# A change to a kernel

A Trainium2 kernel in raw Bass. Each change is traced through the code before it is run; then its result is given, and at the end why.

## The inputs

From the reference program:

~~~python
D_MODEL = 1024
BATCH = 1
SEQ = 256
DEPTH = 1
HEAD_DIM = 64
FOX_HEADS = 8
MOBA_HEADS = 8
FOX_WIDTH = FOX_HEADS * HEAD_DIM
MOBA_WIDTH = MOBA_HEADS * HEAD_DIM
MIX_WIDTH = FOX_WIDTH + MOBA_WIDTH
IN_WIDTH = 4 * FOX_WIDTH + FOX_HEADS + 4 * MOBA_WIDTH
FOX_Q_BLOCK = 128
MOBA_BLOCK = 256
MOBA_TOPK = 3
MOBA_Q_CHUNK = 16
RMS_EPS = 1e-6
kernel_name = "hybrid_fox_moba_block"
_drawn_inputs = setup_inputs
def setup_inputs(seed: int = 0) -> dict:
    key = jax.random.key(seed)
    kx, k1, k2, k3, k4, k5 = jax.random.split(key, 6)
    x = jax.random.normal(kx, (BATCH, SEQ, D_MODEL), jnp.float32)
    norm_pre_g = 1.0 + 0.02 * jax.random.normal(k1, (DEPTH, D_MODEL), jnp.float32)
    w_in = jax.random.normal(k2, (DEPTH, D_MODEL, IN_WIDTH), jnp.float32) * D_MODEL ** -0.5
    fox_forget_b = jax.random.uniform(k3, (DEPTH, FOX_HEADS), jnp.float32, minval=1.0, maxval=5.0)
    w_out = jax.random.normal(k4, (DEPTH, MIX_WIDTH, D_MODEL), jnp.float32) * MIX_WIDTH ** -0.5
    norm_post_g = 1.0 + 0.02 * jax.random.normal(k5, (DEPTH, D_MODEL), jnp.float32)
    return {"x": x, "norm_pre_g": norm_pre_g, "w_in": w_in, "fox_forget_b": fox_forget_b,
            "w_out": w_out, "norm_post_g": norm_post_g}
def setup_inputs(seed=0):
    import zlib
    import numpy as np
    out = dict(_drawn_inputs(seed))
    spreads = {}
    factors = {}
    for name, (base, spread) in spreads.items():
        noise = np.random.default_rng([zlib.crc32(name.encode()), seed]).standard_normal(out[name].shape)
        drawn = base * np.exp(spread * noise) if base else spread * noise
        out[name] = __import__('jax').numpy.asarray(drawn.astype(out[name].dtype))
    for name, factor in factors.items():
        out[name] = (out[name] * factor).astype(out[name].dtype)
    return out
~~~

## The kernel

This version passes the check below. Parts that the changes do not touch are left out, as marked.

~~~python
from contextlib import ExitStack
import concourse.bass as bass
from concourse import mybir
F32 = mybir.dt.float32
F32R = mybir.dt.float32r
ALU = mybir.AluOpType
ACT = mybir.ActivationFunctionType
P = 128
SEQ = 256
D_MODEL = 1024
HEAD_DIM = 64
HEADS = 8
KT = D_MODEL // P
# ... lines 14 to 19 stand in the diff
V_WIDTH = D_MODEL + HEADS
V_PITCH = 1056
V_GROUPS = ((0, HALF), (HALF, HALF + SEQ), (HALF + SEQ, V_WIDTH))
PIECES = (((0, SEQ), (SEQ, HALF), (HALF, HALF + SEQ), (HALF + SEQ, V_WIDTH)), ((0, HALF), (HALF, V_WIDTH)),
          ((0, HALF), (HALF, V_WIDTH)))
PIECED = len(PIECES)
PIECES_BEFORE = (0, 3, 4)
G_UNITS, QK_UNITS = PAIRS, 2 * PAIRS
UNITS = V_UNITS + G_UNITS + QK_UNITS
QK_0 = V_UNITS + G_UNITS
RING = 4
OUT_OWN = 4
OUT_BEHIND = (V_UNITS + 3, V_UNITS + 5, V_UNITS + 11, V_UNITS + 13)
EPS = 1e-6
SCALE = HEAD_DIM ** -0.5
MASKED = -1e32
PARTS = ("hi", "lo")
X_LOADS = ((0, 1), (1, 2), (2, 3), (3, 4), (4, 6), (6, 8))
WARM_UP = 8
N_CONST = 2
PASSES = ((0, 0), (0, 1), (1, 0))
V_PASSES = ((0, 0), (1, 0), (0, 1))
NB = P + SEQ
def hybrid_layer(nc, xt, x, g_pre, w_units, w_f, f_bias, w_out, g_post, out):
    ctx = ExitStack()
    def sb(name, shape, dt=F32):
# ... lines 46 to 51 stand in the diff
        h32 = sb("h32", [P, KT, SEQ])
        h = [sb(f"h_{n}", [P, KT, SEQ], F32R) for n in PARTS]
        squares = sb("squares", [P, KT, SEQ])
        gpre_col = sb("gpre_col", [P, KT])
        gpost_row = sb("gpost_row", [P, D_MODEL])
        wf = sb("wf", [P, KT, HEADS])
# ... lines 58 to 113 stand in the diff
        s_gpost_in, s_xnat_in = sem("gpost_in"), sem("x_nat_in")
        s_raw_in = [sem(f"raw_in{s}") for s in range(RING)]
        s_piece_in = [sem(f"first_piece_{c}_in") for c in range(3)]
        s_wf_in, s_wf = sem("w_f_in"), sem("forget_columns")
        s_raw_out_in = [sem(f"raw_out_in{s}") for s in range(2)]
        s_hi, s_lo = sem("unit_hi"), sem("unit_lo")
        s_piece_hi, s_piece_lo = sem("unit_piece_hi"), sem("unit_piece_lo")
        s_used = sem("unit_used")
        s_ohi, s_olo = sem("out_unit_hi"), sem("out_unit_lo")
        s_pool, s_dve = sem("pool_chain"), sem("dve_chain")
        s_ones, s_const = sem("ones"), sem("constants")
# ... lines 125 to 132 left out
        s_h32, s_hhi, s_hlo = sem("h32_ready"), sem("h_hi"), sem("h_lo")
        s_vhi, s_vlo = sem("v_hi"), sem("v_lo")
        s_gmul, s_gate = sem("gate_products"), sem("gates_ready")
        s_qhi, s_qlo = sem("q_hi"), sem("q_lo")
        s_khi, s_klo = sem("k_hi"), sem("k_lo")
        s_qk = sem("scores_ready")
        s_bias = sem("bias_ready")
        s_logits = sem("logits_ready")
        s_exp = sem("exp_done")
        s_inv, s_norm = sem("row_inv_ready"), sem("probs_normed")
        s_pt = sem("probs_transposed")
        s_pthi, s_ptlo = sem("pt_hi"), sem("pt_lo")
        s_pv = sem("pv_ready")
        s_ycross, s_ysum = sem("y_cross_ready"), sem("y_sum_ready")
        s_y, s_yhi, s_ylo = sem("y_ready"), sem("y_hi"), sem("y_lo")
# ... lines 148 to 156 left out
        def _(sp):
# ... lines 158 to 169 left out
            load_values(0, HALF, D_MODEL, s_raw_in[0])
            load_x(1)
            load_values(1, 0, HALF, s_piece_in[2])
            load_values(1, HALF, D_MODEL, s_raw_in[1])
            for u in range(2, RING):
                load_x(u)
                load_values(u, 0, D_MODEL, s_raw_in[u])
            def load_unit(r, s):
                sp.wait_ge(s_lo, r * RING + s + 1 - RING)
                sp.dma_start(raw[:, s, 0:UNIT], w_units[r * RING + s]).then_inc(s_raw_in[s], 16)
# ... lines 180 to 186 stand in the diff
                else:
                    t = u - len(X_LOADS)
                    sp.dma_start(x_rows[:, t, :], x[:, t, :]).then_inc(s_xrows_in[t], 16)
                sp.wait_ge(s_lo, u + 1 - RING)
                load_values(u, 0, D_MODEL, s_raw_in[u % RING])
            sp.dma_start(fb_row[:, :], f_bias.rearrange("h o -> o h").to_broadcast((P, HEADS))).then_inc(s_fb_in, 16)
            for u in range(V_UNITS, QK_0 + 2 * RING):
# ... lines 194 to 200 stand in the diff
                        load_unit(u // RING, u % RING)
# ... lines 202 to 207 stand in the diff
                sp.wait_ge(s_fin[t][c], 1)
                sp.dma_start(out[t, :, c * HALF:(c + 1) * HALF],
                             x_nat[:, t, c * HALF:(c + 1) * HALF]).then_inc(s_stored, 16)
            sp.wait_ge(s_last, 1)
            sp.dma_start(out[1, :, HALF + SEQ:], x_nat[:, 1, HALF + SEQ:]).then_inc(s_stored, 16)
            sp.wait_ge(s_stored, 16 * (2 * TT + 1))
        @block.gpsimd
        def _(pool):
            done = [0]
            def link(ins):
# ... lines 218 to 220 left out
            def forget_columns(u):
                if u >= RING:
                    pool.wait_ge(s_lo, u + 1 - RING)
                pool.tensor_copy(raw[:, u % RING, D_MODEL:V_WIDTH], wf[:, u, :]).then_inc(s_wf, 1)
            pool.memset(ones[:, :], 1.0).then_inc(s_ones, 1)
            link(pool.memset(ident[:, :], 0.0))
            pool.affine_select(out=ident[:, :], in_=ident[:, :], compare_op=ALU.not_equal, fill=1.0,
                               base=0, pattern=[[-1, P]], channel_multiplier=1).then_inc(s_const, 1)
            pool.memset(ones_row, 1.0).then_inc(s_const, 1)
            pool.wait_ge(s_wf_in, 16)
            for u in range(RING):
                forget_columns(u)
# ... lines 233 to 241 stand in the diff
                                   base=base, pattern=[[-1, m.shape[1]]], channel_multiplier=1).then_inc(s_pool, 1)
# ... lines 243 to 283 stand in the diff
            pool.wait_ge(s_yscaled_last, 1)
            pool.tensor_tensor(x_nat[:, 1, HALF + SEQ:], x_nat[:, 1, HALF + SEQ:], y_post[:, 1, HALF + SEQ:],
                               ALU.add).then_inc(s_last, 1)
        @block.scalar
        def _(act):
            def unit_high(s, n, used=None, width=UNIT):
# ... lines 290 to 292 left out
                if used is not None:
                    act.wait_ge(s_used, used)
# ... lines 295 to 301 stand in the diff
            act.dma_start(wf[:, :, :], w_f).then_inc(s_wf_in, 16)
            act.wait_ge(s_g_in, 16)
# ... lines 304 to 306 left out
            def x_high(j):
                nc.scalar.activation(xg[0][:, j, :], x_t[:, j, :], ACT.Copy,
                                     scale=gpre_col[:, j:j + 1]).then_inc(s_xghi, 1)
            for c, (lo, hi) in enumerate(X_LOADS):
# ... lines 311 to 357 left out
            for n in range(2):
                unit_high(n, 64, V_UNITS + 1 + n)
                part = slice(n * KT // 2, (n + 1) * KT // 2)
                act.wait_ge(s_h32, (n + 1) * KT // 2)
                nc.scalar.activation(h[0][:, part, :], h32[:, part, :], ACT.Copy).then_inc(s_hhi, 1)
# ... lines 363 to 365 left out
            act.dma_start(decay_dram, decay_row).then_inc(s_decay_st, 16)
            unit_high(3, 64, V_UNITS + 4)
            unit_high(0, 80, V_UNITS + 5)
# ... lines 369 to 399 stand in the diff
            def next_high(u):
                unit_high(u % RING, 16 * (u // RING + 1), u + 1 - RING)
            def query_unit(i):
                return QK_0 + 2 * i
            def key_unit(i):
                return QK_0 + 2 * i + 1
# ... lines 406 to 442 stand in the diff
                act.wait_ge(s_group, n + 1)
                nc.scalar.activation(junk[:, t, cols], group, ACT.Square, accum_out=out_sq[:, n:n + 1]).then_inc(s_osq, 1)
                if cols.stop == D_MODEL:
                    act.wait_ge(s_oms, t + 1)
                    act.wait_ge(s_osq, n + 1)
                    nc.scalar.activation(root[:, t:t + 1], out_sq[:, n:n + 1], ACT.Sqrt, bias=ms[:, t:t + 1],
                                         scale=1.0 / D_MODEL).then_inc(s_oroot, 1)
                if n == 2:
                    act.wait_ge(s_ypost, 2)
                    act.wait_ge(s_rstd, 2)
                    nc.scalar.activation(y_post[:, 0, HALF:], y_post[:, 0, HALF:], ACT.Copy,
                                         scale=rstd[:, 0:1]).then_inc(s_yscaled, 1)
# ... lines 455 to 461 left out
        def _(dve):
# ... lines 463 to 516 left out
            def value_low(n, t, c):
                dve.wait_ge(s_vhi, n)
                lo, hi = V_GROUPS[c][0], min(V_GROUPS[c][1], D_MODEL)
                heads = slice(lo // HEAD_DIM, hi // HEAD_DIM)
                nc.vector.scalar_tensor_tensor(out=v[:, t, heads, 1, :],
                                               in0=v_banks[t][c][:, 0:hi - lo].rearrange("p (n d) -> p n d", d=HEAD_DIM),
                                               scalar=rstd[:, t:t + 1], in1=v[:, t, heads, 0, :].bitcast(F32),
                                               op0=ALU.mult, op1=ALU.subtract).then_inc(s_vlo, 1)
            def gate_product(u):
                dve.wait_ge(s_used, u + 1)
                nc.vector.tensor_tensor(gate[:, u - V_UNITS, :], bank[u % 2][:, 0:SEQ], rrow[:, :],
                                        ALU.mult).then_inc(s_gmul, 1)
            def normed_low(n):
                dve.wait_ge(s_hhi, n + 1)
                part = slice(n * KT // 2, (n + 1) * KT // 2)
                nc.vector.tensor_tensor(h[1][:, part, :], h32[:, part, :], h[0][:, part, :].bitcast(F32),
# ... lines 533 to 539 stand in the diff
            value_low(2, 0, 1)
# ... lines 541 to 543 left out
            for t in range(TT):
                last = nc.vector.scalar_tensor_tensor(out=z[:, t, :], in0=v_banks[t][2][:, SEQ:SEQ + HEADS],
                                                      scalar=rstd[:, t:t + 1], in1=fb_row[:, :],
                                                      op0=ALU.mult, op1=ALU.add)
            link(last)
            link(nc.vector.tensor_scalar(size, z, -1.0, None, ALU.mult))
# ... lines 550 to 567 left out
            out_unit_low(0)
# ... lines 569 to 575 left out
            normed_low(1)
# ... lines 577 to 666 stand in the diff
            def times_g(n):
                t, cols, group = out_groups[n]
                dve.wait_ge(s_osq, n + 1)
                kept = group if n == 3 else y_post[:, t, cols]
                nc.vector.tensor_tensor(kept, group, gpost_row[:, cols], ALU.mult).then_inc(s_ypost, 1)
            def out_rstd(t, groups):
                r, half, m = newton[:, 0, t:t + 1], newton[:, 1, t:t + 1], ms[:, t:t + 1]
                for n in groups[:-1]:
                    dve.wait_ge(s_osq, n + 1)
                    if n == groups[0]:
                        ins = nc.vector.tensor_scalar(m, out_sq[:, n:n + 1], 1.0 / D_MODEL, EPS, ALU.mult, ALU.add)
# ... lines 678 to 711 left out
        def _(pe):
# ... lines 713 to 773 left out
            def column_unit(dst, s, x_parts, halfway=None):
                last = products(dst[:, 0:SEQ], lambda a, j: w[a][:, s, j * P:(j + 1) * P],
                                lambda b, j: x_parts[b][:, j, :], KT, halfway)
                last.then_inc(s_used, 1)
# ... lines 778 to 787 left out
            for t in range(TT):
                last = nc.tensor.transpose(f_ps[0:HEADS, t * P:(t + 1) * P], forget[:, 2, t, :], ident[:, :])
            last.then_inc(s_ftr, 1)
            with pe.Fori(V_UNITS // RING + 1, QK_0 // RING) as r:
# ... lines 792 to 858 stand in the diff
                    for a, b in PASSES:
                        wide = wo[b][:, p, cols] if p < OUT_OWN else w[b][:, p - OUT_OWN, cols]
                        last = nc.tensor.matmul(dst, y[a][:, p, t * P:(t + 1) * P], wide,
# ... lines 862 to 894 stand in the diff
    import concourse.bacc as bacc
# ... lines 896 to 898 left out
    group = HEADS * HEAD_DIM
    names = ["qa", "ka", "va", "ga", "fa", "qb", "kb", "vb", "gb"]
    widths = [group] * 4 + [HEADS] + [group] * 4
# ... lines 902 to 931 left out
~~~

## The check

Each version is built for the chip and then run in the instruction-level simulator with its race detector on. The run must end, and the outputs must be finite and agree with the reference within bounds. A version can fail by a data race, a semaphore race, a deadlock, NaN or inf, wrong values, a read of memory that it has not written, or a refusal by the build. The simulator fills memory that was never written with NaN and refuses most reads of bytes that still belong to an earlier tile.

## Change 1, to the kernel above

~~~diff
--- before.py
+++ after.py
@@ -14,6 +14,7 @@
 TT = SEQ // P
 PAIRS = 2 * HEADS // 2
 FOX_PAIRS = HEADS // 2
+QUADS = PAIRS // 2
 HALF = D_MODEL // 2
 UNIT = 1024
 V_UNITS = KT
@@ -46,6 +47,8 @@
         return ctx.enter_context(nc.sbuf_tensor(name, shape, dt))
     def sem(name):
         return ctx.enter_context(nc.semaphore(name))
+    def slope(n):
+        return 2.0 ** (-8.0 * (n + 1) / HEADS)
     with ctx:
         x_t = sb("x_t", [P, KT, SEQ])
         xg = [sb(f"xg_{n}", [P, KT, SEQ], F32R) for n in PARTS]
@@ -58,56 +61,58 @@
         row_ssq = sb("row_ssq", [P, HEADS])
         raw = sb("raw", [P, RING, V_PITCH])
         w = [sb(f"w_{n}", [P, RING, V_PITCH], F32R) for n in PARTS]
-        raw_out = sb("raw_out", [P, 2, UNIT])
         wo = [sb(f"wo_{n}", [P, OUT_OWN, D_MODEL], F32R) for n in PARTS]
         v = sb("v", [P, TT, 2 * HEADS, 2, HEAD_DIM], F32R)
-        q = [sb(f"q_{n}", [P, 2, SEQ], F32R) for n in PARTS]
-        k = [sb(f"k_{n}", [P, SEQ], F32R) for n in PARTS]
-        bias = sb("bias", [P, 2, SEQ])
-        logits = sb("logits", [P, 2, NB])
-        probs = sb("probs", [P, 2, NB])
-        p_t0 = [sb(f"p_t0_{n}", [P, 2, SEQ], F32R) for n in PARTS]
-        p_t1 = [sb(f"p_t1_{n}", [P, 2, P], F32R) for n in PARTS]
+        q = [sb(f"q_{n}", [P, 4, SEQ], F32R) for n in PARTS]
+        k = [sb(f"k_{n}", [P, 2, SEQ], F32R) for n in PARTS]
+        bias = sb("bias", [P, 4, P])
+        probs = sb("probs", [P, 4, NB])
+        p_t0 = [sb(f"p_t0_{n}", [P, 4, SEQ], F32R) for n in PARTS]
+        p_t1 = [sb(f"p_t1_{n}", [P, 4, P], F32R) for n in PARTS]
         gate = sb("gate", [P, PAIRS, SEQ])
-        y_cross = sb("y_cross", [P, SEQ])
-        y_sum = sb("y_sum", [P, SEQ])
-        y32 = sb("y32", [P, SEQ])
+        y_parts = sb("y_parts", [P, 4, SEQ])
         ident = sb("ident", [P, P])
         ones = sb("ones", [P, P])
         causal = sb("causal", [P, P])
         dist = sb("dist", [P, SEQ])
-        slope_col = sb("slope_col", [P, HEADS])
+        q_scale = sb("q_scale", [P, PAIRS - FOX_PAIRS])
         rrow = sb("rrow", [P, SEQ])
         ms = sb("ms", [P, TT])
         root = sb("root", [P, TT])
         rstd = sb("rstd", [P, TT])
         newton = sb("newton", [P, 2, TT])
-        neg_max = sb("neg_max", [P, 4])
-        row_sum = sb("row_sum", [P, 4])
-        row_inv = sb("row_inv", [P, 4])
+        neg_max = sb("neg_max", [P, 8])
+        row_sum = sb("row_sum", [P, 8])
+        row_inv = sb("row_inv", [P, 8])
         out_sq = sb("out_sq", [P, 5])
         fb_row = sb("fb_row", [P, HEADS])
         forget = sb("forget", [P, 4, TT, HEADS])
         y = xg
-        diag = bias[:, 0, 0:SEQ].rearrange("p (t n) -> p t n", t=TT)
+        diag = bias[:, 0:TT, :]
+        y32, y_cross = y_parts[:, 0:2, :], y_parts[:, 2:4, :]
+        raw_out = [y_parts[:, :, :].rearrange("p a n -> p (a n)"), gpost_row[:, :]]
         decay = squares
         x_nat = x_t[:, :, :].rearrange("p a b -> p (a b)").rearrange("p (t d) -> p t d", t=TT)
-        decay_row = logits[0:HEADS, 0, 0:SEQ]
-        ones_row = probs[0:HEADS, 0, 0:SEQ]
+        decay_row = probs[0:HEADS, 0, 0:SEQ]
+        ones_row = probs[0:HEADS, 1, 0:SEQ]
         junk = squares[:, :, :].rearrange("p a b -> p (a b)").rearrange("p (t d) -> p t d", t=TT)
         x_rows = h32[:, :, :].rearrange("p a b -> p (a b)").rearrange("p (t d) -> p t d", t=TT)
         y_post = x_rows
         decay_dram = nc.dram_tensor("decay_rows_scratch", (HEADS, SEQ), F32, kind="Internal").ap()
-        bank = [ctx.enter_context(nc.psum_tensor(f"bank{b}", [P, HALF], F32)) for b in range(8)]
+        unit_banks = [ctx.enter_context(nc.psum_tensor(f"bank{b}", [P, HALF], F32)) for b in range(2)]
+        s_banks = ctx.enter_context(nc.psum_tensor("score_banks", [P, 4, HALF], F32))
+        t_banks = ctx.enter_context(nc.psum_tensor("value_banks", [P, 2, HALF], F32))
+        bank = ([b[:, :] for b in unit_banks] + [s_banks[:, a, :] for a in range(4)] + [t_banks[:, n, :] for n in range(2)])
         v_banks = [[bank[2 + len(V_GROUPS) * t + c] for c in range(len(V_GROUPS))] for t in range(TT)]
         warm_ps, rrow_ps, f_ps = bank[0], bank[1], bank[2]
-        s_ps = [bank[2 + a][:, 0:NB] for a in range(2)]
-        pt0_ps = bank[4][:, :].rearrange("p (a n) -> p a n", a=2)
-        pt1_ps = bank[5][:, 0:2 * P].rearrange("p (a n) -> p a n", a=2)
-        pv_ps = bank[6][:, :].rearrange("p (a n) -> p a n", a=2)
-        out_groups = [(0, slice(0, HALF), bank[7][:, :]), (0, slice(HALF, D_MODEL), bank[0][:, :]),
-                      (1, slice(0, HALF), bank[1][:, :]), (1, slice(HALF, HALF + SEQ), bank[2][:, 0:SEQ]),
-                      (1, slice(HALF + SEQ, D_MODEL), bank[3][:, 0:SEQ])]
+        s_ps = s_banks[:, :, 0:NB]
+        t_ps = t_banks[:, :, :].rearrange("p n (a c) -> p n a c", a=2)
+        q_bank = (0, 0, 0, 0, 0, 1, 1, 0)
+        k_bank = (1, 1, 1, 1, 0, 0, 1, 1)
+        pt1_ps = [bank[b][:, :].rearrange("p (a n) -> p a n", a=4) for b in (1, 0, 0, 3)]
+        out_groups = [(0, slice(0, HALF), bank[1][:, :]), (0, slice(HALF, D_MODEL), bank[2][:, :]),
+                      (1, slice(0, HALF), bank[0][:, :]), (1, slice(HALF, HALF + SEQ), bank[4][:, 0:SEQ]),
+                      (1, slice(HALF + SEQ, D_MODEL), bank[5][:, 0:SEQ])]
         head_rows = [slice(0, HEAD_DIM), slice(HEAD_DIM, P)]
         s_g_in, s_fb_in = sem("g_pre_in"), sem("f_bias_in")
         s_x_in = [sem(f"x_in{c}") for c in range(len(X_LOADS))]
@@ -180,7 +185,7 @@
             def load_out_unit(j):
                 if j > 1:
                     sp.wait_ge(s_olo, j - 1)
-                sp.dma_start(raw_out[:, j % 2, :], w_out[j]).then_inc(s_raw_out_in[j % 2], 16)
+                sp.dma_start(raw_out[j % 2], w_out[j]).then_inc(s_raw_out_in[j % 2], 16)
             for u in range(RING, V_UNITS):
                 if u < len(X_LOADS):
                     load_x(u)
@@ -194,7 +199,6 @@
                 load_unit(u // RING, u % RING)
                 if u in OUT_BEHIND:
                     load_out_unit(OUT_BEHIND.index(u))
-            sp.dma_start(gpost_row[:, :], g_post[0:1, :].to_broadcast((P, D_MODEL))).then_inc(s_gpost_in, 16)
             for i in range(1, PAIRS + 1):
                 for u in range(QK_0 + 6 + 2 * i, QK_0 + 8 + 2 * i):
                     if u < UNITS:
@@ -202,6 +206,8 @@
                     elif u < UNITS + RING:
                         sp.wait_ge(s_lo, u + 1 - RING)
                         sp.dma_start(raw[:, u % RING, 0:UNIT], w_out[OUT_OWN + u - UNITS]).then_inc(s_raw_in[u % RING], 16)
+            sp.wait_ge(s_olo, OUT_OWN)
+            sp.dma_start(gpost_row[:, :], g_post[0:1, :].to_broadcast((P, D_MODEL))).then_inc(s_gpost_in, 16)
             sp.wait_ge(s_h32, KT)
             sp.dma_start(x_nat, x).then_inc(s_xnat_in, 16)
             for t, c in ((0, 0), (0, 1), (1, 0)):
@@ -233,9 +239,13 @@
             pool.memset(causal[:, :], 0.0).then_inc(s_pool, 1)
             pool.iota(dist[:, :], pattern=[[1, SEQ]], base=-P, channel_multiplier=-1,
                       allow_small_or_imprecise_dtypes=True).then_inc(s_pool, 1)
-            for n in range(HEADS):
-                pool.memset(slope_col[:, n:n + 1], 2.0 ** (-8.0 * (n + 1) / HEADS) / SCALE).then_inc(s_pool, 1)
-            done[0] += 2 + HEADS
+            for n in range(1, HEADS, 2):
+                pool.memset(q_scale[:, n // 2:n // 2 + 1], SCALE / slope(n)).then_inc(s_pool, 1)
+            done[0] += 2 + HEADS // 2
+            pool.wait_ge(s_pool, done[0])
+            for n in range(0, HEADS, 2):
+                pool.memset(q_scale[head_rows[0], n // 2:n // 2 + 1], SCALE / slope(n)).then_inc(s_pool, 1)
+            done[0] += HEADS // 2
             pool.wait_ge(s_pool, done[0])
             for m, base in ((causal, 0), (dist, P)):
                 pool.affine_select(out=m[:, :], in_=m[:, :], compare_op=ALU.is_ge, fill=MASKED,
@@ -243,41 +253,44 @@
                 done[0] += 1
             for u in range(RING, V_UNITS):
                 forget_columns(u)
+            pool.wait_ge(s_pool, done[0])
             def fox_bias(i):
                 heads, mask = slice(2 * i, 2 * i + 2), causal[:, :].unsqueeze(1).to_broadcast((P, 2, P))
-                pool.tensor_tensor(bias[:, :, 0:P], decay[:, heads, 0:P], mask, ALU.add).then_inc(s_bias, 1)
+                own = slice(2 * (i % 2), 2 * (i % 2) + 2)
+                pool.tensor_tensor(bias[:, own, :], decay[:, heads, 0:P], mask, ALU.add).then_inc(s_bias, 1)
                 pool.tensor_tensor(decay[:, heads, P:SEQ], decay[:, heads, P:SEQ], mask, ALU.add).then_inc(s_bias, 1)
-            def moba_bias(i):
-                n = 2 * i - HEADS
-                slopes = slope_col[:, n:n + 2].unsqueeze(2).to_broadcast((P, 2, P))
-                for lo, hi in ((0, P), (P, SEQ)):
-                    pool.tensor_tensor(bias[:, :, lo:hi], dist[:, lo:hi].unsqueeze(1).to_broadcast((P, 2, P)),
-                                       slopes, ALU.mult).then_inc(s_bias, 1)
             def norm_probs(i):
                 pool.wait_ge(s_inv, i + 1)
+                b = i % 2
                 for t, (lo, hi) in enumerate(((0, P), (P, NB))):
-                    pool.tensor_tensor(probs[:, :, lo:hi], probs[:, :, lo:hi],
-                                       row_inv[:, t::2].unsqueeze(2).to_broadcast((P, 2, hi - lo)),
+                    own = probs[:, 2 * b:2 * b + 2, lo:hi]
+                    pool.tensor_tensor(own, own, row_inv[:, 4 * b + t:4 * b + 4:2].unsqueeze(2).to_broadcast((P, 2, hi - lo)),
                                        ALU.mult).then_inc(s_norm, 1)
-            def y_low(i):
-                pool.wait_ge(s_yhi, i + 1)
-                pool.tensor_tensor(y[1][:, i, :], y32[:, :], y[0][:, i, :].bitcast(F32), ALU.subtract).then_inc(s_ylo, 1)
-            pool.wait_ge(s_pool, done[0])
+            def y_low(d):
+                pool.wait_ge(s_yhi, d + 1)
+                pool.tensor_tensor(y[1][:, 2 * d:2 * d + 2, :], y32[:, :, :], y[0][:, 2 * d:2 * d + 2, :].bitcast(F32),
+                                   ALU.subtract).then_inc(s_ylo, 1)
             pool.wait_ge(s_decay_in, 16)
             fox_bias(0)
+            fox_bias(1)
+            norm_probs(0)
             pool.wait_ge(s_logits, 4)
-            norm_probs(0)
-            fox_bias(1)
-            for i in range(2, PAIRS):
-                norm_probs(i - 1)
-                pool.wait_ge(s_logits, 4 * i)
-                if i < FOX_PAIRS:
-                    fox_bias(i)
-                else:
-                    moba_bias(i)
-                y_low(i - 2)
-            norm_probs(PAIRS - 1)
-            y_low(PAIRS - 2)
+            fox_bias(2)
+            norm_probs(1)
+            pool.wait_ge(s_logits, 8)
+            fox_bias(3)
+            norm_probs(2)
+            norm_probs(3)
+            y_low(0)
+            norm_probs(4)
+            norm_probs(5)
+            y_low(1)
+            norm_probs(6)
+            norm_probs(7)
+            y_low(2)
+            pool.wait_ge(s_yhi, QUADS)
+            pool.tensor_tensor(y[1][:, PAIRS - 2, :], y32[:, 0, :], y[0][:, PAIRS - 2, :].bitcast(F32),
+                               ALU.subtract).then_inc(s_ylo, 1)
             pool.wait_ge(s_xnat_in, 16)
             pool.wait_ge(s_yscaled, 1)
             pool.tensor_tensor(x_nat[:, 0, HALF:], x_nat[:, 0, HALF:], y_post[:, 0, HALF:], ALU.add).then_inc(s_fin[0][1], 1)
@@ -295,7 +308,7 @@
                 nc.scalar.activation(w[0][:, s, 0:width], raw[:, s, 0:width], ACT.Copy).then_inc(s_hi, 1)
             def out_unit_high(j):
                 act.wait_ge(s_raw_out_in[j % 2], 16 * (j // 2 + 1))
-                nc.scalar.activation(wo[0][:, j, :], raw_out[:, j % 2, :], ACT.Copy).then_inc(s_ohi, 1)
+                nc.scalar.activation(wo[0][:, j, :], raw_out[j % 2], ACT.Copy).then_inc(s_ohi, 1)
             act.dma_start(gpre_col[:, :], g_pre).then_inc(s_g_in, 16)
             act.wait_ge(s_ones, 1)
             nc.scalar.activation(root[:, 0:1], ones[:, 0:1], ACT.Sqrt).then_inc(s_table, 1)
@@ -369,31 +382,39 @@
             act.wait_ge(s_decay_st, 16)
             act.dma_start(decay[:, :, :], decay_dram.partition_broadcast(P)).then_inc(s_decay_in, 16)
             unit_high(1, 80, V_UNITS + 6)
-            def probs_high(i):
-                act.wait_ge(s_pt, i + 1)
-                nc.scalar.activation(p_t0[0][:, :, :], pt0_ps, ACT.Copy).then_inc(s_pthi, 1)
-                nc.scalar.activation(p_t1[0][:, :, :], pt1_ps, ACT.Copy).then_inc(s_pthi, 1)
+            def probs_high(d):
+                for n in range(2):
+                    act.wait_ge(s_pt, 2 * d + 1 + n)
+                    nc.scalar.activation(p_t0[0][:, 2 * n:2 * n + 2, :], t_ps[:, n, :, :], ACT.Copy).then_inc(s_pthi, 1)
+                nc.scalar.activation(p_t1[0][:, :, :], pt1_ps[d], ACT.Copy).then_inc(s_pthi, 1)
             def exps(i):
                 for a in range(2):
                     act.wait_ge(s_logits, 4 * i + 2 * a + 2)
                     for t, (lo, hi) in enumerate(((0, P), (P, NB))):
-                        c = 2 * a + t
-                        nc.scalar.activation(probs[:, a, lo:hi], logits[:, a, lo:hi], ACT.Exp,
-                                             bias=neg_max[:, c:c + 1], scale=-1.0,
+                        own, c = probs[:, 2 * (i % 2) + a, lo:hi], 4 * (i % 2) + 2 * a + t
+                        nc.scalar.activation(own, own, ACT.Exp, bias=neg_max[:, c:c + 1], scale=-1.0,
                                              accum_out=row_sum[:, c:c + 1]).then_inc(s_exp, 1)
-            def y_high(i):
-                act.wait_ge(s_y, i + 1)
-                nc.scalar.activation(y[0][:, i, :], y32[:, :], ACT.Copy).then_inc(s_yhi, 1)
-            def cross_rows(i):
-                act.wait_ge(s_pv, i + 1)
+            def cross_rows(d):
+                act.wait_ge(s_pv, 2 * d + 2)
                 for a, own in enumerate(head_rows):
-                    nc.scalar.activation(y_cross[own, :], pv_ps[head_rows[1], a, :], ACT.Copy).then_inc(s_ycross, 1)
-            def query_high(i, b):
+                    nc.scalar.activation(y_cross[own, :, :], t_ps[head_rows[1 - a], :, a, :], ACT.Copy).then_inc(s_ycross, 1)
+            def y_high(d):
+                act.wait_ge(s_y, d + 1)
+                nc.scalar.activation(y[0][:, 2 * d:2 * d + 2, :], y32[:, :, :], ACT.Copy).then_inc(s_yhi, 1)
+            def last_cross_rows(n):
+                act.wait_ge(s_pv, PAIRS - 1 + n)
+                for a, own in enumerate(head_rows):
+                    nc.scalar.activation(y_cross[own, n, :], t_ps[head_rows[1 - a], n, a, :], ACT.Copy).then_inc(s_ycross, 1)
+            def last_y_high(n):
+                act.wait_ge(s_y, QUADS + n)
+                nc.scalar.activation(y[0][:, PAIRS - 2 + n, :], y32[:, n, :], ACT.Copy).then_inc(s_yhi, 1)
+            def query_high(i):
                 act.wait_ge(s_used, QK_0 + 1 + 2 * i)
-                nc.scalar.activation(q[0][:, b, :], bank[0][:, 0:SEQ], ACT.Copy).then_inc(s_qhi, 1)
+                scale = 1.0 if i < FOX_PAIRS else q_scale[:, i - FOX_PAIRS:i - FOX_PAIRS + 1]
+                nc.scalar.activation(q[0][:, i % 4, :], bank[q_bank[i]][:, 0:SEQ], ACT.Copy, scale=scale).then_inc(s_qhi, 1)
             def key_high(i):
                 act.wait_ge(s_used, QK_0 + 2 + 2 * i)
-                nc.scalar.activation(k[0][:, :], bank[1][:, 0:SEQ], ACT.Copy).then_inc(s_khi, 1)
+                nc.scalar.activation(k[0][:, i % 2, :], bank[k_bank[i]][:, 0:SEQ], ACT.Copy).then_inc(s_khi, 1)
             def gates_silu():
                 act.wait_ge(s_gmul, PAIRS)
                 nc.scalar.activation(gate[:, :, :], gate[:, :, :], ACT.Silu).then_inc(s_gate, 1)
@@ -406,37 +427,53 @@
             act.wait_ge(s_const, N_CONST)
             next_high(query_unit(1))
             gates_silu()
-            query_high(0, 0)
+            query_high(0)
             next_high(key_unit(1))
             out_unit_high(2)
             key_high(0)
             next_high(query_unit(2))
             nc.scalar.activation(out_sq[:, 0:1], rstd[:, 0:1], ACT.Exp).then_inc(s_table, 1)
-            query_high(1, 1)
+            query_high(1)
             out_unit_high(3)
+            next_high(key_unit(2))
+            key_high(1)
+            next_high(query_unit(3))
+            query_high(2)
+            next_high(key_unit(3))
+            next_high(query_unit(4))
             exps(0)
-            key_high(1)
-            next_high(key_unit(2))
-            next_high(query_unit(3))
-            for i in range(2, PAIRS):
-                query_high(i, i % 2)
-                probs_high(i - 2)
-                next_high(key_unit(i + 1))
-                if i > 2:
-                    y_high(i - 3)
-                exps(i - 1)
-                key_high(i)
-                next_high(query_unit(i + 2))
-                cross_rows(i - 2)
-            y_high(PAIRS - 3)
-            probs_high(PAIRS - 2)
-            next_high(key_unit(PAIRS + 1))
+            key_high(2)
+            exps(1)
+            next_high(key_unit(4))
+            query_high(3)
+            next_high(query_unit(5))
+            key_high(3)
+            next_high(key_unit(5))
+            act.wait_ge(s_olo, OUT_OWN)
+            for d in range(1, QUADS - 1):
+                query_high(2 * d + 2)
+                probs_high(d - 1)
+                next_high(query_unit(2 * d + 4))
+                exps(2 * d)
+                key_high(2 * d + 2)
+                exps(2 * d + 1)
+                next_high(key_unit(2 * d + 4))
+                query_high(2 * d + 3)
+                cross_rows(d - 1)
+                next_high(query_unit(2 * d + 5))
+                key_high(2 * d + 3)
+                y_high(d - 1)
+                next_high(key_unit(2 * d + 5))
+            probs_high(QUADS - 2)
+            exps(PAIRS - 2)
             exps(PAIRS - 1)
-            cross_rows(PAIRS - 2)
-            y_high(PAIRS - 2)
-            probs_high(PAIRS - 1)
-            cross_rows(PAIRS - 1)
-            y_high(PAIRS - 1)
+            cross_rows(QUADS - 2)
+            y_high(QUADS - 2)
+            probs_high(QUADS - 1)
+            for n in range(2):
+                last_cross_rows(n)
+            for n in range(2):
+                last_y_high(n)
             nc.scalar.activation(junk[:, 0, 0:1], rstd[:, 0:1], ACT.Sqrt).then_inc(s_table, 1)
             act.wait_ge(s_table, 3)
             for n, (t, cols, group) in enumerate(out_groups):
@@ -533,7 +570,7 @@
                                         ALU.subtract).then_inc(s_hlo, 1)
             def out_unit_low(j):
                 dve.wait_ge(s_ohi, j + 1)
-                nc.vector.tensor_tensor(wo[1][:, j, :], raw_out[:, j % 2, :], wo[0][:, j, :].bitcast(F32),
+                nc.vector.tensor_tensor(wo[1][:, j, :], raw_out[j % 2], wo[0][:, j, :].bitcast(F32),
                                         ALU.subtract).then_inc(s_olo, 1)
             gate_product(V_UNITS)
             value_low(1, 0, 0)
@@ -577,90 +614,125 @@
             unit_low(1, 18)
             gate_product(V_UNITS + 7)
             out_unit_low(1)
-            def probs_low(i, n):
-                dst, src = ((p_t0, pt0_ps), (p_t1, pt1_ps))[n]
-                dve.wait_ge(s_pthi, 2 * i + n + 1)
-                nc.vector.tensor_tensor(dst[1][:, :, :], src, dst[0][:, :, :].bitcast(F32),
+            def probs_low(d, n):
+                dst, src = ((p_t0[1][:, 2 * n:2 * n + 2, :], p_t0[0][:, 2 * n:2 * n + 2, :]) if n < 2 else
+                            (p_t1[1][:, :, :], p_t1[0][:, :, :]))
+                dve.wait_ge(s_pthi, 3 * d + n + 1)
+                nc.vector.tensor_tensor(dst, t_ps[:, n, :, :] if n < 2 else pt1_ps[d], src.bitcast(F32),
                                         ALU.subtract).then_inc(s_ptlo, 1)
             def row_logits(i):
                 dve.wait_ge(s_qk, i + 1)
-                dve.wait_ge(s_bias, 2 * i + 2)
+                if i < FOX_PAIRS:
+                    dve.wait_ge(s_bias, 2 * i + 2)
                 for a in range(2):
+                    n = 2 * (i % 2) + a
                     if i < FOX_PAIRS:
-                        biases = bias[:, a, 0:P], decay[:, 2 * i + a, :]
+                        biases, scale = (bias[:, n, :], decay[:, 2 * i + a, :]), SCALE
                     else:
-                        biases = bias[:, a, P:SEQ], bias[:, a, :]
+                        biases, scale = (dist[:, P:SEQ], dist[:, :]), slope(2 * (i - FOX_PAIRS) + a)
                     for t, (lo, hi) in enumerate(((0, P), (P, NB))):
-                        c = 2 * a + t
-                        nc.vector.tensor_tensor_reduce(out=logits[:, a, lo:hi], in0=s_ps[a][:, lo:hi], in1=biases[t],
-                                                       scale=-SCALE, scalar=3.0e38, op0=ALU.add, op1=ALU.min,
+                        c = 2 * n + t
+                        nc.vector.tensor_tensor_reduce(out=probs[:, n, lo:hi], in0=s_ps[:, n, lo:hi], in1=biases[t],
+                                                       scale=-scale, scalar=3.0e38, op0=ALU.add, op1=ALU.min,
                                                        accum_out=neg_max[:, c:c + 1]).then_inc(s_logits, 1)
             def row_inverses(i):
                 dve.wait_ge(s_exp, 4 * i + 4)
-                nc.vector.reciprocal(row_inv[:, :], row_sum[:, :]).then_inc(s_inv, 1)
-            def query_low(i, b):
+                own = slice(4 * (i % 2), 4 * (i % 2) + 4)
+                nc.vector.reciprocal(row_inv[:, own], row_sum[:, own]).then_inc(s_inv, 1)
+            def query_low(i):
                 dve.wait_ge(s_qhi, i + 1)
-                nc.vector.tensor_tensor(q[1][:, b, :], bank[0][:, 0:SEQ], q[0][:, b, :].bitcast(F32),
-                                        ALU.subtract).then_inc(s_qlo, 1)
+                high = q[0][:, i % 4, :].bitcast(F32)
+                if i < FOX_PAIRS:
+                    ins = nc.vector.tensor_tensor(q[1][:, i % 4, :], bank[q_bank[i]][:, 0:SEQ], high, ALU.subtract)
+                else:
+                    ins = nc.vector.scalar_tensor_tensor(out=q[1][:, i % 4, :], in0=bank[q_bank[i]][:, 0:SEQ],
+                                                         scalar=q_scale[:, i - FOX_PAIRS:i - FOX_PAIRS + 1], in1=high,
+                                                         op0=ALU.mult, op1=ALU.subtract)
+                ins.then_inc(s_qlo, 1)
             def key_low(i):
                 dve.wait_ge(s_khi, i + 1)
-                nc.vector.tensor_tensor(k[1][:, :], bank[1][:, 0:SEQ], k[0][:, :].bitcast(F32),
+                nc.vector.tensor_tensor(k[1][:, i % 2, :], bank[k_bank[i]][:, 0:SEQ], k[0][:, i % 2, :].bitcast(F32),
                                         ALU.subtract).then_inc(s_klo, 1)
-            def gated(i):
-                dve.wait_ge(s_ycross, 2 * i + 2)
+            def gated(d):
+                dve.wait_ge(s_ycross, 2 * d + 2)
+                if d:
+                    dve.wait_ge(s_ylo, d)
                 for a, own in enumerate(head_rows):
-                    nc.vector.tensor_tensor(y_sum[own, :], pv_ps[head_rows[0], a, :], y_cross[own, :],
+                    nc.vector.tensor_tensor(y32[own, :, :], t_ps[own, :, a, :], y_cross[own, :, :],
                                             ALU.add).then_inc(s_ysum, 1)
-                if i:
-                    dve.wait_ge(s_ylo, i)
-                dve.wait_ge(s_ysum, 2 * i + 2)
-                nc.vector.tensor_tensor(y32[:, :], y_sum[:, :], gate[:, i, :], ALU.mult).then_inc(s_y, 1)
+                dve.wait_ge(s_ysum, 2 * d + 2)
+                nc.vector.tensor_tensor(y32[:, :, :], y32[:, :, :], gate[:, 2 * d:2 * d + 2, :], ALU.mult).then_inc(s_y, 1)
+            def last_gated(n):
+                dve.wait_ge(s_ycross, PAIRS + 2 * n)
+                dve.wait_ge(s_ylo, QUADS - 1)
+                for a, own in enumerate(head_rows):
+                    nc.vector.tensor_tensor(y32[own, n, :], t_ps[own, n, a, :], y_cross[own, n, :],
+                                            ALU.add).then_inc(s_ysum, 1)
+                dve.wait_ge(s_ysum, PAIRS + 2 * n)
+                nc.vector.tensor_tensor(y32[:, n, :], y32[:, n, :], gate[:, PAIRS - 2 + n, :], ALU.mult).then_inc(s_y, 1)
             def next_low(u):
                 unit_low(u % RING, u + 1)
             def query_unit(i):
                 return QK_0 + 2 * i
             def key_unit(i):
                 return QK_0 + 2 * i + 1
+            dve.wait_ge(s_const, N_CONST)
             next_low(query_unit(1))
-            query_low(0, 0)
+            query_low(0)
             next_low(key_unit(1))
             out_unit_low(2)
             key_low(0)
             next_low(query_unit(2))
-            query_low(1, 1)
+            query_low(1)
+            out_unit_low(3)
+            next_low(key_unit(2))
+            key_low(1)
+            next_low(query_unit(3))
+            query_low(2)
             row_logits(0)
-            out_unit_low(3)
+            row_logits(1)
+            next_low(key_unit(3))
             row_inverses(0)
-            key_low(1)
-            next_low(key_unit(2))
+            key_low(2)
+            next_low(query_unit(4))
+            row_inverses(1)
+            next_low(key_unit(4))
+            query_low(3)
+            next_low(query_unit(5))
+            key_low(3)
             dve.wait_ge(s_gate, 1)
-            for i in range(2, PAIRS):
-                if i > 2:
-                    dve.wait_ge(s_norm, 2 * i - 2)
-                query_low(i, i % 2)
-                probs_low(i - 2, 0)
-                row_logits(i - 1)
-                probs_low(i - 2, 1)
-                if i == 2:
-                    next_low(query_unit(3))
-                    row_inverses(1)
-                next_low(key_unit(i + 1))
-                if i > 2:
-                    row_inverses(i - 1)
-                key_low(i)
-                next_low(query_unit(i + 2))
-                gated(i - 2)
-            probs_low(PAIRS - 2, 0)
+            for d in range(1, QUADS - 1):
+                next_low(key_unit(2 * d + 3))
+                query_low(2 * d + 2)
+                probs_low(d - 1, 0)
+                probs_low(d - 1, 1)
+                row_logits(2 * d)
+                probs_low(d - 1, 2)
+                row_logits(2 * d + 1)
+                next_low(query_unit(2 * d + 4))
+                row_inverses(2 * d)
+                key_low(2 * d + 2)
+                row_inverses(2 * d + 1)
+                next_low(key_unit(2 * d + 4))
+                query_low(2 * d + 3)
+                gated(d - 1)
+                key_low(2 * d + 3)
+                next_low(query_unit(2 * d + 5))
+            row_logits(PAIRS - 2)
             row_logits(PAIRS - 1)
-            probs_low(PAIRS - 2, 1)
+            probs_low(QUADS - 2, 0)
+            row_inverses(PAIRS - 2)
+            probs_low(QUADS - 2, 1)
+            probs_low(QUADS - 2, 2)
+            row_inverses(PAIRS - 1)
             next_low(key_unit(PAIRS + 1))
-            row_inverses(PAIRS - 1)
-            gated(PAIRS - 2)
-            probs_low(PAIRS - 1, 0)
-            probs_low(PAIRS - 1, 1)
-            gated(PAIRS - 1)
-            dve.wait_ge(s_yhi, PAIRS)
-            nc.vector.tensor_tensor(y[1][:, PAIRS - 1, :], y32[:, :], y[0][:, PAIRS - 1, :].bitcast(F32),
+            gated(QUADS - 2)
+            for n in range(3):
+                probs_low(QUADS - 1, n)
+            for n in range(2):
+                last_gated(n)
+            dve.wait_ge(s_yhi, QUADS + 1)
+            nc.vector.tensor_tensor(y[1][:, PAIRS - 1, :], y32[:, 1, :], y[0][:, PAIRS - 1, :].bitcast(F32),
                                     ALU.subtract).then_inc(s_ylo_last, 1)
             dve.wait_ge(s_gpost_in, 16)
             dve.wait_ge(s_xnat_in, 16)
@@ -792,67 +864,98 @@
                 for s in range(RING):
                     pe.wait_ge(s_gmul, r * RING + s - V_UNITS - 1)
                     gate_unit(s, r * RING + s)
-            def scores(i, b):
+            def scores(i):
                 pe.wait_ge(s_qhi, i + 1)
                 pe.wait_ge(s_qlo, i + 1)
                 pe.wait_ge(s_khi, i + 1)
                 pe.wait_ge(s_klo, i + 1)
+                if i >= 2:
+                    pe.wait_ge(s_logits, 4 * i - 4)
                 for t, (lo, hi) in enumerate(((0, P), (P, NB))):
                     for n, (x, z) in enumerate(PASSES):
                         for a, own in enumerate(head_rows):
-                            last = nc.tensor.matmul(s_ps[a][:, lo:hi], q[x][own, b, t * P:(t + 1) * P],
-                                                    k[z][own, 0:hi - lo], start=n == 0, stop=n == len(PASSES) - 1)
+                            last = nc.tensor.matmul(s_ps[:, 2 * (i % 2) + a, lo:hi], q[x][own, i % 4, t * P:(t + 1) * P],
+                                                    k[z][own, i % 2, 0:hi - lo], start=n == 0, stop=n == len(PASSES) - 1)
                 last.then_inc(s_qk, 1)
-            def transposes(i):
-                pe.wait_ge(s_norm, 2 * i + 2)
+            def transposes(d):
+                if d:
+                    pe.wait_ge(s_ysum, 2 * d)
+                for n in range(2):
+                    pe.wait_ge(s_norm, 4 * d + 2 * n + 2)
+                    for a in range(2):
+                        c = 2 * n + a
+                        nc.tensor.transpose(t_ps[:, n, a, 0:P], probs[:, c, 0:P], ident[:, :])
+                        nc.tensor.transpose(t_ps[:, n, a, P:SEQ], probs[:, c, P:2 * P], ident[:, :])
+                        last = nc.tensor.transpose(pt1_ps[d][:, c, :], probs[:, c, 2 * P:3 * P], ident[:, :])
+                    last.then_inc(s_pt, 1)
+            def values(i):
+                n = i % 2
+                pe.wait_ge(s_ptlo, 3 * (i // 2) + 3)
                 for a in range(2):
-                    nc.tensor.transpose(pt0_ps[:, a, 0:P], probs[:, a, 0:P], ident[:, :])
-                    nc.tensor.transpose(pt0_ps[:, a, P:SEQ], probs[:, a, P:2 * P], ident[:, :])
-                    last = nc.tensor.transpose(pt1_ps[:, a, :], probs[:, a, 2 * P:3 * P], ident[:, :])
-                last.then_inc(s_pt, 1)
-            def values(i):
-                pe.wait_ge(s_ptlo, 2 * i + 2)
-                for a in range(2):
-                    both, high = pv_ps[:, a, :], pv_ps[head_rows[0], a, :]
+                    c = 2 * n + a
+                    both, high = t_ps[:, n, a, :], t_ps[head_rows[0], n, a, :]
                     v_0, v_1 = (v[:, t, 2 * i + a, :, :] for t in range(TT))
-                    nc.tensor.matmul(both, v_0, p_t0[0][:, a, :], start=a == 0, stop=False)
+                    nc.tensor.matmul(both, v_0, p_t0[0][:, c, :], start=a == 0, stop=False)
                     if a == 0:
-                        nc.tensor.matmul(both[:, P:SEQ], v_1, p_t1[0][:, a, :], start=False, stop=False)
-                    nc.tensor.matmul(high[:, P:SEQ], v_1[:, 0, :], p_t1[1][:, a, :], start=False, stop=False)
-                    nc.tensor.matmul(high, v_0[:, 0, :], p_t0[1][:, a, :], start=False, stop=False)
-                last = nc.tensor.matmul(both[:, P:SEQ], v_1, p_t1[0][:, a, :], start=False, stop=True)
+                        nc.tensor.matmul(both[:, P:SEQ], v_1, p_t1[0][:, c, :], start=False, stop=False)
+                    nc.tensor.matmul(high[:, P:SEQ], v_1[:, 0, :], p_t1[1][:, c, :], start=False, stop=False)
+                    nc.tensor.matmul(high, v_0[:, 0, :], p_t0[1][:, c, :], start=False, stop=False)
+                last = nc.tensor.matmul(both[:, P:SEQ], v_1, p_t1[0][:, c, :], start=False, stop=True)
                 last.then_inc(s_pv, 1)
-            def query(i, b, halfway=None):
+            def query(i, halfway=None):
                 pe.wait_ge(s_lo, QK_0 + 1 + 2 * i)
-                column_unit(bank[0], 2 * b, h, halfway)
-            def key(i, b):
+                column_unit(bank[q_bank[i]], 2 * (i % 2), h, halfway)
+            def key(i):
                 pe.wait_ge(s_lo, QK_0 + 2 + 2 * i)
-                column_unit(bank[1], 2 * b + 1, h)
+                column_unit(bank[k_bank[i]], 2 * (i % 2) + 1, h)
             pe.wait_ge(s_hlo, 1)
             pe.wait_ge(s_gmul, G_UNITS - 1)
-            query(0, 0, lambda: pe.wait_ge(s_hlo, 2))
+            query(0, lambda: pe.wait_ge(s_hlo, 2))
             pe.wait_ge(s_gmul, G_UNITS)
-            key(0, 0)
+            key(0)
             pe.wait_ge(s_qlo, 1)
-            query(1, 1)
-            scores(0, 0)
-            key(1, 1)
-            def attend(i, b, first=False):
-                pe.wait_ge(s_qlo, i)
-                query(i, b)
-                if not first:
-                    pe.wait_ge(s_ptlo, 2 * i - 4)
-                transposes(i - 2)
-                pe.wait_ge(s_logits, 4 * i - 4)
-                scores(i - 1, 1 - b)
-                key(i, b)
-                if not first:
-                    pe.wait_ge(s_ysum, 2 * i - 4)
-                values(i - 2)
+            query(1)
+            pe.wait_ge(s_klo, 1)
+            key(1)
+            pe.wait_ge(s_qlo, 2)
+            query(2)
+            scores(0)
+            scores(1)
+            pe.wait_ge(s_klo, 2)
+            key(2)
+            pe.wait_ge(s_qlo, 3)
+            query(3)
+            pe.wait_ge(s_klo, 3)
+            key(3)
+            pe.wait_ge(s_qlo, 4)
+            query(4)
+            pe.wait_ge(s_klo, 4)
             pe.wait_ge(s_vlo, len(V_GROUPS) * TT)
-            attend(2, 0, first=True)
-            for i in range(3, PAIRS):
-                attend(i, i % 2)
+            transposes(0)
+            scores(2)
+            scores(3)
+            pe.wait_ge(s_qlo, 5)
+            key(4)
+            pe.wait_ge(s_ptlo, 3)
+            query(5)
+            values(0)
+            values(1)
+            pe.wait_ge(s_klo, 5)
+            key(5)
+            pe.wait_ge(s_qlo, 6)
+            query(6)
+            pe.wait_ge(s_klo, 6)
+            transposes(1)
+            scores(4)
+            scores(5)
+            pe.wait_ge(s_qlo, 7)
+            key(6)
+            pe.wait_ge(s_ptlo, 6)
+            query(7)
+            values(2)
+            values(3)
+            pe.wait_ge(s_klo, 7)
+            key(7)
             def out_part(g, pairs):
                 t, cols, dst = out_groups[g]
                 for p in pairs:
@@ -862,33 +965,36 @@
                                                 start=p == 0 and (a, b) == PASSES[0],
                                                 stop=p == PAIRS - 1 and (a, b) == PASSES[-1])
                 return last
+            pe.wait_ge(s_qlo, 8)
+            transposes(2)
+            scores(6)
+            scores(7)
             pe.wait_ge(s_olo, OUT_OWN)
-            pe.wait_ge(s_ylo, OUT_OWN)
-            out_part(0, range(0, 4))
-            pe.wait_ge(s_ptlo, 2 * PAIRS - 4)
-            transposes(PAIRS - 2)
+            pe.wait_ge(s_ylo, 1)
+            out_part(0, range(0, 2))
+            pe.wait_ge(s_ylo, 2)
+            out_part(0, range(2, 4))
             pe.wait_ge(s_logits, 4 * PAIRS - 4)
-            scores(PAIRS - 1, 1)
-            out_part(1, range(0, 2))
-            pe.wait_ge(s_lo, UNITS + 2)
-            pe.wait_ge(s_ylo, PAIRS - 2)
-            out_part(0, range(4, 6))
-            pe.wait_ge(s_ysum, 2 * PAIRS - 4)
-            values(PAIRS - 2)
-            out_part(1, range(2, 6))
-            pe.wait_ge(s_ptlo, 2 * PAIRS - 2)
-            transposes(PAIRS - 1)
+            out_part(1, range(0, 4))
+            values(4)
+            values(5)
             out_part(2, range(0, 4))
-            pe.wait_ge(s_ysum, 2 * PAIRS - 2)
-            values(PAIRS - 1)
             pe.wait_ge(s_logits, 4 * PAIRS)
+            transposes(3)
             out_part(3, range(0, 4))
             out_part(4, range(0, 4))
-            out_part(2, range(4, 6))
+            values(6)
+            values(7)
+            pe.wait_ge(s_lo, UNITS + 2)
+            pe.wait_ge(s_ylo, 3)
+            for g in range(3):
+                out_part(g, range(4, 6))
             pe.wait_ge(s_lo, UNITS + 4)
-            pe.wait_ge(s_ylo, PAIRS - 1)
+            pe.wait_ge(s_ylo, QUADS)
+            for g in range(2):
+                out_part(g, range(6, 7))
             pe.wait_ge(s_ylo_last, 1)
-            for g, first in enumerate((6, 6, 6, 4, 4)):
+            for g, first in enumerate((7, 7, 6, 4, 4)):
                 out_part(g, range(first, PAIRS)).then_inc(s_group, 1)
 def kernel(**inputs):
     import numpy as np
~~~

### Trace

1. Hunks in order.
- Constants: `QUADS` = 4, and `slope(n)`.
- SBUF: `raw_out`, `logits`, `y_cross`, `y_sum`, `y32` and `slope_col` go. `q` has 4 slots, `k` 2, `probs` and `bias` 4, `p_t0` and `p_t1` 4. `y_parts` and `q_scale` are new. `raw_out` aliases `y_parts` and `gpost_row`; `decay_row` and `ones_row` lie in `probs`.
- PSUM: 2 unit banks, 4 score banks (2-5), 2 value banks (6-7), with tables `q_bank`, `k_bank`, `pt1_ps`, `out_groups`.
- SP: `gpost_row` is loaded later, behind `s_olo` 4.
- Pool: `q_scale` memsets; the MoBA bias is removed; `y_low` works per quad.
- ACT, DVE, PE: softmax, transposes and gating are regrouped into quads, with new waits on `s_pt`, `s_pthi`, `s_ptlo`, `s_ycross`, `s_ysum`, `s_y`, `s_yhi`, `s_ylo`.

2. SBUF bytes per partition. x_t 8192, xg 16384, h32 8192, h 16384, squares 8192, gpost 4096, raw 16896, w 33792, wo 32768, v 16384: 161280. q 8192, k 4096, bias 2048, probs 6144, p_t0 8192, p_t1 4096, gate 8192, y_parts 4096: 45056, giving 206336. ident, ones, causal 1536, dist and rrow 2048, wf 256, forget 256, other small ones about 270: about 210700. The Trainium skill's SBUF page leaves about 208 KiB. It fits. PSUM is 2+4+2 = 8 banks.

3. Does a borrowed buffer get overwritten early? `y_parts` holds out units 0 and 2. ACT writes `y_cross` only after `act.wait_ge(s_olo, OUT_OWN)`, and DVE's `gated(0)` waits for `s_ycross` 2. Unit 2 loads after `s_olo` 1, unit 3 after 2. The `gpost_row` load waits for `s_olo` 4, and DVE waits for `s_gpost_in`. Each reuse has its wait.

4. `q_scale`: four full columns with odd slopes, a wait, then rows 0:64 with even slopes; the increments 2+4, then 4, match `done`. Readers are ACT and DVE from i=4 on. Pool waits for `s_pool` before `fox_bias`, whose `s_bias` gates `row_logits(0)`, whose `s_logits` gates `exps(0)`. `dist` is ordered for DVE the same way. Value: (q·k·SCALE/slope + dist)·(-slope) is the negated logit, and slopes 2^-(n+1) scale exactly. `dist[:, P:SEQ]` is j-p for tile 0 and `dist[:, :]` is j-(128+p) for tile 1, both masked.

5. Unit banks on PE. q0..q4 use bank 0 behind `s_qlo` 1..4; k0..k3 use bank 1 behind `s_klo` 1..3. T0 puts pt1 in bank 1 after `s_klo` 4. k4 goes to bank 0 after `s_qlo` 5; q5 to bank 1 after `s_ptlo` 3; k5 to bank 0 after `s_klo` 5; q6 to bank 1 after `s_qlo` 6; T1 pt1 to bank 0 after `s_klo` 6; k6 to bank 1 after `s_qlo` 7; q7 to bank 0 after `s_ptlo` 6; k7 to bank 1 after `s_klo` 7; T2 pt1 to bank 0 after `s_qlo` 8. T3 pt1 uses bank 3 after `s_logits` 32. No bank is overwritten unread.

6. Score banks: `scores(i)` uses 2+2(i%2)+a and waits for `s_logits` 4i-4, the end of `row_logits(i-2)`. `scores(1)` now writes banks 4 and 5, once `v_banks[0][2]` and `[1][0]`, before the printed wait on `s_vlo`. Is that unordered? It waits for `s_klo` 2 and `s_qlo` 2, DVE increments later than every `value_low`, since none stands after the start of the softmax code and all six precede `query_low(0)`. The skill's PSUM page gives VectorE a strict FIFO, though its VectorE page has the warning that the emptying of the pipe after an op is no visibility fence for a same-engine read after write. Here the question is a PSUM read long finished. ACT's reads precede through `s_vhi`. Whether PE waits on `s_vlo` in the omitted lines is unseen. This is the thinnest edge.

7. Output groups: group 0 in bank 1 starts after `scores(7)` with `s_klo` 8; group 1 in bank 2 after `s_logits` 28; group 2 in bank 0 after `values(5)` behind `s_ptlo` 9; groups 3 and 4 in banks 4 and 5 after `s_logits` 32. Bank 3 is in no group. Pairs: g0 and g1 cover 0-3, 4-5, 6, 7; g2 0-3, 4-5, 6-7; g3 and g4 0-3, 4-7. Each pair once.

8. `probs` reuse. `row_logits(2)` follows `probs_low(0,1)`, which implies `s_pt` 2. `row_logits(6)` has no such predecessor; is T2 still reading `probs`? It waits for `s_qk` 7 from `scores(6)`, issued after T2. The skill's TensorE page states that matmuls start and end in program order, and a transpose is a matmul. So T2 has ended. `row_sum` and `row_inv` slots are ordered by norm, T, `s_qk`. The initial `ones_row` is written before `s_const`, which DVE awaits; `decay_row` is stored before `s_decay_in`, hence before `s_bias`.

9. Other slots. `key_high(i)` follows `exps(i-2)`, which implies `scores(i-2)` ended; i=2, 4, 7 all fit. `query_high(4)` overwrites slot 0 long after `exps(0)`. `fox_bias(2)` waits for `s_logits` 4 and `fox_bias(3)` for 8. `probs_high(d)` follows `cross_rows(d-1)`, which waited for `s_pv` 2d.

10. Value arithmetic. Rows 0:64 of `t_ps[..a..]` hold the high product, 64:128 the low. a=0: `y_cross` rows 0:64 take 64:128, and `y32` adds own 0:64. a=1: `y_cross` rows 64:128 take 0:64, and own adds 64:128. Both sum high and low. `start=a == 0` clears bank 6+n once; a=1 finds clear bits and overwrites. One PSUM input per DVE op, equal quadrants. T(d) waits for `s_ysum` 2d before overwriting.

11. Tail counts: `s_ycross` and `s_ysum` reach 6 after d=2, then 8 and 10, matching PAIRS+2n. `s_y` 3 then 4, 5 matches QUADS+n. `s_yhi` 4 frees Pool, 5 frees DVE. `s_ylo` ends at 4, matching `QUADS`. `last_gated` waits for `s_ylo` 3 before touching `y32`. ACT's `last_cross_rows(1)` reads bank 7 while DVE is in bank 6.

12. Deadlock. ACT highs: units 18..27, then 28-31 and 32-35; DVE lows follow the same order. First: `exps(0)` sits behind unit 24, which needs `s_used` 21 (q2) and `s_lo` 21; PE's q2 needs `s_qlo` 2, available. Then `row_logits(1)` needs `s_bias` 4, and Pool issues `fox_bias(1)` before `norm_probs(0)`. Middle, d=1: T0 needs `s_norm` 4; `row_logits(3)` needs `s_bias` 8, after `s_logits` 8; unit 30 needs `s_used` 27 (q5), behind `s_ptlo` 3, given before it. Last: T2 needs `s_norm` 12, with norms 4 and 5 ahead of `y_low(1)`; unit 35 needs `s_used` 32 (k7), needing `s_lo` 32 from unit 31; T3 needs `s_ysum` 6 and `s_norm` 16, with norms 6 and 7 ahead of `y_low(2)`. No cycle appears.

13. Weighing: no fault was found. The riskiest new access is `scores(1)` into banks 4 and 5, closed by the wait for `s_klo` 2 behind all value reads on DVE; next is `row_logits(6)` over `probs`, closed by `dve.wait_ge(s_qk, i + 1)` with TensorE's ordered completion. The forecast is that the version passes, with a data race as the remaining risk.

Verdict before the run: it passes the check (chance of passing: 82 in 100).

### Result

The version passed the check. It also gave the right result on a Trainium2 chip.

## Why change 1 passed

A near version failed with a data race:

~~~text
RaceCondition: Serialization hazard (Pool instruction with Q7 core 4 writing SBUF partitions 64-79 then Pool instruction with Q7 core 0 writing SBUF partitions 64-79): the earlier instruction is Pool instruction #15 and engine Pool is only synchronized with Pool instructions through #6 when the current instruction issues; two Q7 cores both reading, or both writing, the same 16 SBUF partitions at the same time can corrupt data and hang the Pool engine (seen on trn2 hardware). Make the Pool engine wait for the earlier instruction's completion before it issues the current one.
Earlier instruction:
[cut]
~~~

From that version to this one:

~~~diff
--- before.py
+++ after.py
@@ -240,7 +240,11 @@
             pool.iota(dist[:, :], pattern=[[1, SEQ]], base=-P, channel_multiplier=-1,
                       allow_small_or_imprecise_dtypes=True).then_inc(s_pool, 1)
-            for n in range(HEADS):
-                pool.memset(q_scale[head_rows[n % 2], n // 2:n // 2 + 1], SCALE / slope(n)).then_inc(s_pool, 1)
-            done[0] += 2 + HEADS
+            for n in range(1, HEADS, 2):
+                pool.memset(q_scale[:, n // 2:n // 2 + 1], SCALE / slope(n)).then_inc(s_pool, 1)
+            done[0] += 2 + HEADS // 2
+            pool.wait_ge(s_pool, done[0])
+            for n in range(0, HEADS, 2):
+                pool.memset(q_scale[head_rows[0], n // 2:n // 2 + 1], SCALE / slope(n)).then_inc(s_pool, 1)
+            done[0] += HEADS // 2
             pool.wait_ge(s_pool, done[0])
             for m, base in ((causal, 0), (dist, P)):
~~~

The easiest place to break was the `q_scale` fill on Pool. The near version wrote `q_scale[head_rows[n % 2], n // 2:n // 2 + 1]`, so odd `n` starts at partition 64. The Q7 cores are counted from the operand's start partition, so there core 0 writes partitions 64-79. In a full-width operand that starts at 0, core 4 writes them.

The message names exactly that pair of cores. As printed, it names the earlier one only as Pool instruction #15. The earlier one is likely the `causal` memset or the `dist` iota, and the later one likely the `n = 1` memset. They touch different tensors, so the clash is over partitions rather than bytes, and no wait stood between them. The rule comes from the message: Pool must wait for the earlier completion.

The passing version first writes full columns with `q_scale[:, n // 2:n // 2 + 1]`, which start at 0. After `pool.wait_ge(s_pool, done[0])`, with 2 + 4 counted, it overwrites only `head_rows[0]`, again starting at 0. Each core therefore keeps its own partitions in this fill, and the wait also orders the overwrite of the same bytes. A variant without that wait was not run.

The trace in hindsight. Step 4 came closest. It recounted the 2 + 4 and 4 increments and noted the wait between the full columns and rows 0:64, but it asked only about readers and values. It never asked which Q7 core writes which partitions, the fault the near version had. The forecast rests on the other closures: bank reuse in steps 5 to 7, `probs` reuse in step 8 and the wait order in step 12.

Step 6 rests partly on left-out lines, since only two `value_low` calls are printed. The simulator pass shows no race reported on banks 4 and 5; the chip run gave the right result.

To carry over. When a change adds Pool compute instructions on a partial partition range, compare each operand's start partition with those of Pool instructions not yet waited for, even on other tensors: a shifted start gives the same 16 partitions to another Q7 core.
